# A change to a kernel

A Trainium2 kernel in Tile. Each change is traced through the code before it is run; then its result is given, and at the end why.

## The inputs

From the reference program:

~~~python
D_MODEL = 1024
BATCH = 1
SEQ = 512
DEPTH = 4
DEC_BATCH = 8
DEC_SEQ = 4
PAST_LEN = 4096
PAGE_SIZE = 128
N_MIXERS = 4
N_POOL_L = (DEPTH + 3) // 4
N_CONV_L = (DEPTH + 2) // 4
N_GM_L = (DEPTH + 1) // 4
N_SC_L = DEPTH // 4
POOL_WINDOWS = (2, 4, 8, 16)
N_POOL_GROUPS = len(POOL_WINDOWS)
POOL_GROUP = D_MODEL // N_POOL_GROUPS
POOL_BUF = max(POOL_WINDOWS) - 1
CONV_WIDTH = 31
D_CONV = D_MODEL
CONV_BUF = CONV_WIDTH - 1
CHUNK = 128
D_GM = D_MODEL
N_GM_GROUPS = 4
GM_GROUP = D_GM // N_GM_GROUPS
SC_WIDTH = 3
SC_BUF = SC_WIDTH - 1
D_FF = -(-8 * D_MODEL // (3 * 256)) * 256
EPS = 1e-6
kernel_name = 'hybrid_pool_conv_gmlp_shortconv_decode_step'
_drawn_inputs = setup_inputs
def setup_inputs(seed: int = 0) -> dict:
    key = jax.random.key(seed)
    ks = iter(jax.random.split(key, 40))
    f32 = jnp.float32
    def nrm(shape, scale):
        return jax.random.normal(next(ks), shape, f32) * scale
    def gain(shape):
        return 1.0 + nrm(shape, 0.1)
    D = D_MODEL
    return {
        'x_prompt': nrm((BATCH, SEQ, D), 1.0),
        'x_sample': nrm((DEC_BATCH, DEC_SEQ, D), 1.0),
        'state_pool': nrm((N_POOL_L, DEC_BATCH, POOL_BUF, D), 1.0),
        'state_conv': nrm((N_CONV_L, DEC_BATCH, CONV_BUF, D_CONV), 0.5),
        'state_shortconv': nrm((N_SC_L, DEC_BATCH, SC_BUF, D), 1.0),
        'norm_mix': gain((DEPTH, D)),
        'norm_ffn': gain((DEPTH, D)),
        'norm_final': gain((D,)),
        'pool_w': nrm((N_POOL_L, N_POOL_GROUPS, POOL_GROUP, POOL_GROUP), POOL_GROUP ** -0.5),
        'pool_scale': gain((N_POOL_L, D)),
        'conv_w_in': nrm((N_CONV_L, D, 2 * D_CONV), D ** -0.5),
        'conv_b_in': nrm((N_CONV_L, 2 * D_CONV), 0.02),
        'conv_dw': nrm((N_CONV_L, CONV_WIDTH, D_CONV), CONV_WIDTH ** -0.5),
        'conv_dw_b': nrm((N_CONV_L, D_CONV), 0.02),
        'conv_ln_g': gain((N_CONV_L, D_CONV)),
        'conv_ln_b': nrm((N_CONV_L, D_CONV), 0.02),
        'conv_w_out': nrm((N_CONV_L, D_CONV, D), D_CONV ** -0.5),
        'gm_w_in': nrm((N_GM_L, D, 2 * D_GM), D ** -0.5),
        'gm_ln_g': gain((N_GM_L, D_GM)),
        'gm_ln_b': nrm((N_GM_L, D_GM), 0.02),
        'gm_w_s': nrm((N_GM_L, N_GM_GROUPS, CHUNK, CHUNK), CHUNK ** -0.5),
        'gm_b_s': gain((N_GM_L, N_GM_GROUPS, CHUNK)),
        'gm_w_out': nrm((N_GM_L, D_GM, D), D_GM ** -0.5),
        'sc_w_in': nrm((N_SC_L, D, 3 * D), D ** -0.5),
        'sc_conv': nrm((N_SC_L, SC_WIDTH, D), SC_WIDTH ** -0.5),
        'sc_w_out': nrm((N_SC_L, D, D), D ** -0.5),
        'ffn_w_in': nrm((DEPTH, D, 2 * D_FF), D ** -0.5),
        'ffn_w_out': nrm((DEPTH, D_FF, D), D_FF ** -0.5),
    }
def setup_inputs(seed=0):
    import zlib
    import numpy as np
    out = dict(_drawn_inputs(seed))
    spreads = {}
    factors = {'conv_b_in': 2.752, 'conv_ln_b': 4.567, 'gm_ln_b': 2.86}
    for name, (base, spread) in spreads.items():
        noise = np.random.default_rng([zlib.crc32(name.encode()), seed]).standard_normal(out[name].shape)
        drawn = base * np.exp(spread * noise) if base else spread * noise
        out[name] = __import__('jax').numpy.asarray(drawn.astype(out[name].dtype))
    for name, factor in factors.items():
        out[name] = (out[name] * factor).astype(out[name].dtype)
    return out
~~~

## The kernel

This version passes the check below.

~~~python
from contextlib import ExitStack
import concourse.bass as bass
import concourse.tile as tile
from concourse import mybir
from concourse._compat import with_exitstack
from concourse.masks import make_identity
F32 = mybir.dt.float32
F32R = mybir.dt.float32r
I32 = mybir.dt.int32
AF = mybir.ActivationFunctionType
ALU = mybir.AluOpType
PSUM = bass.MemoryType.PSUM
P = 128
D = 1024
NC = D // P
SEQ = 512
DB, DS = 8, 4
NS = DB * DS
DFF = 2816
NF = DFF // P
HF = NF // 2
DEPTH = 4
EPS = 1e-6
WIN = (2, 4, 8, 16)
PB, CB, SB = 15, 30, 2
CW, SW = 31, 3
CH = 128
NG = 4
HP = SEQ // 2
HW = (HP, HP + NS)
HO = (0, HP)
NT = SEQ + NS
TW = HP + NS
C_MIX = 0
C_FFN = C_MIX + DEPTH * NC
C_FIN = C_FFN + DEPTH * NC
C_PSC = C_FIN + NC
C_CB = C_PSC + NC
C_DW = C_CB + 2 * NC
C_DWB = C_DW + CW * NC
C_LNG = C_DWB + NC
C_LNB = C_LNG + NC
C_SC = C_LNB + NC
N_COL = C_SC + SW * NC
PM = {
    "first": (0, P, P), "same": (512, P, P), "new": (1024, NS, NS),
    "state": (1152, NS, DB * PB), "prev": (1280, 16, P),
}
PM_COLS = 1536
@with_exitstack
def trunk_kernel(
    ctx: ExitStack,
    tc: tile.TileContext,
    xA, xB, xt, xs, g0, pmc, par, st_pool, st_conv, st_sc,
    w_pool, w_cin, w_cout, w_gin, w_gout, w_sin, w_sout, w_fin, w_fout,
    gm_g, gm_b, wsT, wsS, gm_bs,
    o_y, o_pp, o_ps, o_psn, o_cp, o_cs, o_vp, o_vs, o_sp, o_ss,
):
    nc = tc.nc
    A, B = 0, 1
    cp = ctx.enter_context(tc.tile_pool(name="cp", bufs=1))
    ap = ctx.enter_context(tc.tile_pool(name="ap", bufs=NBUF))
    wp = ctx.enter_context(tc.tile_pool(name="wp", bufs=WBUF))
    sp = ctx.enter_context(tc.tile_pool(name="sp", bufs=1))
    pp = ctx.enter_context(tc.tile_pool(name="pp", bufs=8, space=PSUM))
    ctx.enter_context(tc.manual_schedule())
    dve, act, pool = nc.vector, nc.scalar, nc.gpsimd
    def T(name, dt=F32):
        return ap.tile([P, TW], dt, tag="A", name=name)
    def PS(name):
        return pp.tile([P, 512], F32, tag="ps", name=name)
    def b3(v, n=DB):
        return v.rearrange("p (b l) -> p b l", b=n)
    x = [cp.tile([P, NC, HW[h]], F32, tag=f"x{h}", name=f"x{h}") for h in (A, B)]
    colsT = cp.tile([P, N_COL], F32, tag="par", name="colsT")
    cpre = cp.tile([P, NC, CB], F32, tag="cpre", name="cpre")
    ones = cp.tile([P, P], F32, tag="ones", name="ones")
    dve.memset(ones, 1.0)
    def col(i):
        return colsT[:, i : i + 1]
    class Step:
        def __init__(self, loads, mm, evac, flush=False, fill=0.0):
            self.loads, self.mm, self.evac = loads, mm, evac
            self.flush, self.fill = flush, fill
    class Load:
        def __init__(self, src, n, name, share=0):
            self.src, self.n, self.name, self.share = src, n, name, share
            self.raw = self.hi = self.lo = None
        def dma(self):
            self.raw = wp.tile([P, 1024], F32, tag="raw", name=f"raw_{self.name}")[:, : self.n]
            nc.sync.dma_start(self.raw, self.src)
        def split(self):
            n, k = self.n, self.n - self.share
            raw = self.raw
            self.hi = wp.tile([P, 1024], F32R, tag="hi", name=f"hi_{self.name}")[:, :n]
            act.copy(self.hi, raw)
            self.lo = wp.tile([P, 1024], F32R, tag="lo", name=f"lo_{self.name}")[:, :n]
            dve.tensor_sub(self.lo[:, :k], raw[:, :k], self.hi[:, :k].bitcast(F32))
            if self.share:
                pool.tensor_sub(self.lo[:, k:], raw[:, k:], self.hi[:, k:].bitcast(F32))
        def tiles(self):
            for k in range(self.n // P):
                s = slice(k * P, (k + 1) * P)
                yield self.hi[:, s], self.lo[:, s]
    class Stream:
        def __init__(self):
            self.steps, self.loads = [], []
            self.nd = self.ns = 0
            self.pending, self.jobs, self.credit = [], [], 0.0
        def add(self, loads, mm, evac, flush=False, fill=0.0):
            for l in loads:
                if l not in self.loads[-6:]:
                    self.loads.append(l)
            self.steps.append(Step(loads, mm, evac, flush, fill))
        def do(self, fn):
            self.steps.append(fn)
        def job(self, gen):
            self.jobs.append(gen)
        def background(self, budget):
            self.credit = min(self.credit + budget, 2 * budget)
            while self.jobs and self.credit > 0:
                try:
                    v = next(self.jobs[0])
                except StopIteration:
                    self.jobs.pop(0)
                    continue
                if v is None:
                    return
                self.credit -= v
        def drain(self):
            while self.jobs:
                for _ in self.jobs.pop(0):
                    pass
        def advance(self):
            self.pending = [g for g in self.pending if next(g, self) is not self]
        def run(self):
            cur = -1
            for st in self.steps:
                if not isinstance(st, Step):
                    st()
                    continue
                for l in st.loads:
                    cur = max(cur, self.loads.index(l))
                while self.nd < min(cur + 1 + AHEAD, len(self.loads)):
                    self.loads[self.nd].dma()
                    self.nd += 1
                while self.ns < min(cur + 1 + AHEAD, len(self.loads)):
                    self.loads[self.ns].split()
                    self.ns += 1
                while self.nd < min(cur + 1 + AHEAD + WBUF, len(self.loads)):
                    self.loads[self.nd].dma()
                    self.nd += 1
                if st.flush:
                    while self.pending:
                        self.advance()
                ps = st.mm([t for l in st.loads for t in l.tiles()])
                self.advance()
                self.pending.append(st.evac(ps))
                self.background(st.fill)
            while self.pending:
                self.advance()
    S = Stream()
    def mm(wt, acts, halves, name):
        ps = {h: PS(f"ps_{name}_{h}") for h in halves}
        last = len(wt) - 1
        for k, (hi, lo) in enumerate(wt):
            for i, (w, part) in enumerate(((hi, 0), (hi, 1), (lo, 0))):
                for h in halves:
                    nc.tensor.matmul(
                        ps[h][:, : HW[h]],
                        w,
                        acts[h][k][part][:, : HW[h]],
                        start=(k == 0 and i == 0),
                        stop=(k == last and i == 2),
                    )
        return ps
    def rsqrt_(ms, shape_of, mk):
        wi, t = mk("ri"), mk("rt")
        wv, tv = shape_of(wi), shape_of(t)
        dve.tensor_scalar(wv.bitcast(I32), ms.bitcast(I32), 1, None, op0=ALU.logical_shift_right)
        dve.tensor_scalar(wv.bitcast(I32), wv.bitcast(I32), -1, -575186465, op0=ALU.mult, op1=ALU.add)
        for k in (64.0, 16.0, 4.0):
            dve.scalar_tensor_tensor(tv, wv, k, wv, op0=ALU.mult, op1=ALU.mult)
            dve.tensor_mul(tv, tv, ms)
            dve.scalar_tensor_tensor(wv, tv, -3.0, wv, op0=ALU.add, op1=ALU.mult)
        return wi
    def col_rsqrt(acc, h, name):
        w = HW[h]
        ps = PS(f"st_{name}")
        nc.tensor.matmul(ps[:, :w], ones, acc[:, :w], start=True, stop=True)
        ms = T(f"ms_{name}")
        dve.tensor_scalar(ms[:, :w], ps[:, :w], 1.0 / D, EPS, op0=ALU.mult, op1=ALU.add)
        return rsqrt_(ms[:, :w], lambda t: t[:, :w], lambda n: T(f"{n}_{name}"))
    class Norm:
        def __init__(self, gcol, name):
            self.g, self.name = gcol, name
            self.acc = [None, None]
            self.hs = [[None] * NC, [None] * NC]
            self.r = [None, None]
            self.sq = {}
        def square(self, h, c):
            w = HW[h]
            q = self.sq[h, c] = T(f"sq_{self.name}_{h}_{c}")
            act.activation(q[:, :w], x[h][:, c, :], AF.Square)
        def add_square(self, h, c, eng):
            w = HW[h]
            q = self.sq.pop((h, c))
            if c == 0:
                self.acc[h] = q
            else:
                eng.tensor_add(self.acc[h][:, :w], self.acc[h][:, :w], q[:, :w])
        def hi(self, h, c):
            t = T(f"hH_{self.name}_{h}_{c}", F32R)
            act.activation(t[:, : HW[h]], x[h][:, c, :], AF.Identity, scale=col(self.g + c))
            self.hs[h][c] = (t, None)
        def lo(self, h, c):
            w = HW[h]
            hi = self.hs[h][c][0]
            t = T(f"hL_{self.name}_{h}_{c}", F32R)
            dve.scalar_tensor_tensor(
                t[:, :w], x[h][:, c, :], col(self.g + c), hi[:, :w].bitcast(F32),
                op0=ALU.mult, op1=ALU.subtract,
            )
            self.hs[h][c] = (hi, t)
        def finish(self, h):
            if self.r[h] is None:
                self.r[h] = col_rsqrt(self.acc[h], h, f"{self.name}_{h}")
    def feed(n, hcs, eng):
        for h, c in hcs:
            n.hi(h, c)
        for h, c in hcs:
            n.square(h, c)
        yield
        for h, c in hcs:
            n.lo(h, c)
        for h, c in hcs:
            n.add_square(h, c, eng)
    def split(src, w, name):
        hi = T(f"H_{name}", F32R)
        lo = T(f"L_{name}", F32R)
        act.copy(hi[:, :w], src)
        return hi, lo
    def split_lo(parts, src, w, eng):
        hi, lo = parts
        eng.tensor_sub(lo[:, :w], src, hi[:, :w].bitcast(F32))
    def add_x(ps, h, c):
        w = HW[h]
        dve.tensor_add(x[h][:, c, :], ps[:, :w], x[h][:, c, :])
    def cols_of(src, name, share):
        return [Load(src[:, i], 1024, f"{name}_{i}", share) for i in range(2)]
    def ffn(layer, n, nxt, halves=(0, 1), rel=False, fill=(0.0, 0.0), tail=0):
        eng = pool if rel else dve
        hn = "".join(map(str, halves))
        for pi, (j0, j1) in enumerate(((0, HF), (HF, NF))):
            K = j1 - j0
            acts = [[None] * K, [None] * K]
            sil = {}
            def gate_evac(ps, j):
                for h in halves:
                    n.finish(h)
                for h in halves:
                    w = HW[h]
                    t = sil[j, h] = T(f"t_{layer}_{j}_{h}")
                    dve.tensor_mul(t[:, :w], ps[h][:, :w], n.r[h][:, :w])
                    act.activation(t[:, :w], t[:, :w], AF.Silu)
                yield
            def up_evac(ps, j, acts, j0):
                q = {}
                for h in halves:
                    w = HW[h]
                    q[h] = T(f"q_{layer}_{j}_{h}")
                    dve.tensor_mul(q[h][:, :w], ps[h][:, :w], n.r[h][:, :w])
                for h in halves:
                    w = HW[h]
                    t = sil.pop((j, h))
                    eng.tensor_mul(q[h][:, :w], q[h][:, :w], t[:, :w])
                    acts[h][j - j0] = split(q[h][:, :w], w, f"p_{layer}_{j}_{h}")
                yield
                for h in halves:
                    w = HW[h]
                    split_lo(acts[h][j - j0], q[h][:, :w], w, eng)
            for j in range(j0, j1):
                lg, lu = cols_of(w_fin[layer, j], f"fi{layer}_{j}_{hn}", 320 if rel else 0)
                S.add([lg], lambda wt, j=j: mm(wt, n.hs, halves, f"g{layer}_{j}"),
                      lambda ps, j=j: gate_evac(ps, j), flush=(j == j0), fill=fill[0])
                S.add([lu], lambda wt, j=j: mm(wt, n.hs, halves, f"u{layer}_{j}"),
                      lambda ps, j=j, acts=acts, j0=j0: up_evac(ps, j, acts, j0), fill=fill[0])
            def out_evac(ps, m, hs, last):
                for h in hs:
                    add_x(ps[h], h, m)
                if last and layer + 1 < DEPTH:
                    yield from feed(nxt, [(h, m) for h in hs], eng)
                elif last:
                    for h in hs:
                        nxt.square(h, m)
                    yield
                    for h in hs:
                        nxt.add_square(h, m, eng)
                yield
            ks = (j0 + (K + 1) // 2, j1)
            lds = []
            for m in range(NC):
                src = w_fout[layer, m]
                nm = f"fo{layer}_{pi}_{m}_{hn}"
                lds.append([
                    Load(src[:, a * P : b * P], (b - a) * P, f"{nm}_{a}", 192 if rel else 0)
                    for a, b in ((j0, ks[0]), ks)
                ])
            seq = [(m, halves) for m in range(NC)]
            if pi == 1 and tail:
                seq = [(m, halves) for m in range(NC - tail)]
                seq += [(m, (h,)) for h in halves for m in range(NC - tail, NC)]
            for i, (m, hs) in enumerate(seq):
                S.add(lds[m],
                      lambda wt, m=m, hs=hs, acts=acts: mm(wt, acts, hs, f"o{layer}_{pi}_{m}"),
                      lambda ps, m=m, hs=hs, last=(pi == 1): out_evac(ps, m, hs, last),
                      flush=(i == 0), fill=fill[1])
    def out_proj(src, acts, n, name, halves=(0, 1), rel=False, fill=0.0, between=None):
        hn = "".join(map(str, halves))
        eng = pool if rel else dve
        def evac(ps, m):
            for h in halves:
                add_x(ps[h], h, m)
            yield from feed(n, [(h, m) for h in halves], eng)
        for q in range(NC // 2):
            for i, l in enumerate(cols_of(src[q], f"{name}_{q}_{hn}", 320 if rel else 0)):
                m = 2 * q + i
                S.add([l], lambda wt, m=m: mm(wt, acts, halves, f"{name}_{m}"),
                      lambda ps, m=m: evac(ps, m), flush=(m == 0), fill=fill)
                if between:
                    between(m)
    blocks = [(A, 0, P), (A, P, P), (B, 0, P), (B, P, P), (B, HP, NS)]
    consts = cp.tile([P, PM_COLS], F32, tag="consts", name="pm")
    def pm(g, kind):
        o, n, _ = PM[kind]
        return consts[:, o + g * n : o + (g + 1) * n]
    def q4(t):
        return [t[:, 256 * g : 256 * (g + 1)] for g in range(NG)]
    ht = []
    t = wp.tile([P, 1024], F32, tag="hi", name="ht_0")
    nc.sync.dma_start(t, xt[0])
    ht.append(q4(t))
    ht.append([T(f"ht_1_{g}") for g in range(NG)])
    for g in range(NG):
        act.dma_start(ht[1][g][:, :256], q4(xt[1])[g])
    gBt = wp.tile([P, 1024], F32, tag="lo", name="gB")
    nc.sync.dma_start(gBt, g0.partition_broadcast(P)[:, 0, :])
    gB = q4(gBt)
    act.dma_start(consts, pmc)
    wpool = [Load(w_pool[:, i], 1024, f"pool{i}") for i in range(2)]
    for l in wpool:
        l.dma()
    nc.sync.dma_start(x[A], xA)
    act.dma_start(colsT, par)
    for b in (2, 3):
        ht.append([T(f"ht_{b}_{g}") for g in range(NG)])
        for g in range(NG):
            act.dma_start(ht[b][g][:, :256], q4(xt[b])[g])
    ht.append([T(f"ht_4_{g}") for g in range(NG)])
    stt = [T(f"stp_{g}") for g in range(NG)]
    for g in range(NG):
        pool.dma_start(ht[4][g][:NS, :256], q4(xs)[g])
        pool.dma_start(stt[g][: DB * PB, :256], q4(st_pool)[g])
    nf0 = Norm(C_FFN, "f0")
    def pool_half(h):
        w = HW[h]
        bl = [b for b in range(5) if blocks[b][0] == h]
        nb = len(bl)
        mv = sp.tile([P, nb, 2], F32, tag=f"pmv{h}", name=f"pmv{h}")
        dve.memset(mv, 1.0)
        for i, b in enumerate(bl):
            n = blocks[b][2]
            st = sp.tile([P, NG, 6], F32, tag=f"pst{b}", name=f"pst{b}")
            for g in range(NG):
                dve.bn_stats(out=st[:n, g, :], in_=ht[b][g][:n, :256])
            dve.bn_aggr(out=mv[:n, i, :], in_=st[:n])
            yield 1.4
        ms = sp.tile([P, nb], F32, tag=f"pms{h}", name=f"pms{h}")
        dve.tensor_mul(ms, mv[:, :, 0], mv[:, :, 0])
        dve.scalar_tensor_tensor(ms, ms, EPS, mv[:, :, 1], op0=ALU.add, op1=ALU.add)
        rs = rsqrt_(ms, lambda t: t, lambda n: sp.tile([P, nb], F32, tag=f"p{n}{h}", name=f"p{n}{h}"))
        yield 2.5
        for g in range(NG):
            for i, b in enumerate(bl):
                n = blocks[b][2]
                v = ht[b][g][:n, :256]
                dve.scalar_tensor_tensor(
                    v, v, rs[:n, i : i + 1], gB[g][:n, :256], op0=ALU.mult, op1=ALU.mult
                )
                gs = slice(256 * g, 256 * (g + 1))
                if b == 3:
                    nc.sync.dma_start(o_pp[:, gs], v[P - PB :])
                if b == 4:
                    nc.sync.dma_start(o_psn[:, gs], v)
            yield 1.0
        dact = [None] * NC
        def means(c):
            g = c // 2
            pd = PS(f"pd_{h}_{c}")
            mms = []
            for b in bl:
                _, o, n = blocks[b]
                if n == P:
                    mms.append((ht[b], P, o, P, pm(g, "first" if b == 0 else "same"), True))
                    if b > 0:
                        mms.append((ht[b - 1], P, o, 16, pm(g, "prev"), False))
                else:
                    mms.append((ht[b], NS, o, NS, pm(g, "new")[:NS], True))
                    mms.append((stt, DB * PB, o, NS, pm(g, "state")[: DB * PB], False))
            for i, (t, k, o, n, rhs, start) in enumerate(mms):
                nc.tensor.matmul(
                    pd[:, o : o + n], t[g][:k, (c % 2) * P : (c % 2 + 1) * P], rhs,
                    start=start, stop=(i + 1 == len(mms) or mms[i + 1][5]),
                )
            return pd
        def dsplit(c, pd):
            dact[c] = split(pd[:, :w], w, f"d_{h}_{c}")
            split_lo(dact[c], pd[:, :w], w, dve)
        def project(c):
            g = c // 2
            src = wpool[g // 2]
            wt = []
            for k in range(2):
                s = slice((g % 2) * 512 + k * 256 + (c % 2) * P, (g % 2) * 512 + k * 256 + (c % 2 + 1) * P)
                wt.append((src.hi[:, s], src.lo[:, s]))
            return mm(wt, {h: dact[2 * g : 2 * g + 2]}, (h,), f"pw_{c}")[h]
        def residual(c, ps):
            dve.scalar_tensor_tensor(
                x[h][:, c, :], ps[:, :w], col(C_PSC + c), x[h][:, c, :], op0=ALU.mult, op1=ALU.add
            )
            return feed(nf0, [(h, c)], pool)
        pend = []
        for c in range(0, NC, 2):
            pds = [means(c), means(c + 1)]
            yield None
            for i in range(2):
                dsplit(c + i, pds[i])
                yield 0.5
        if h == A:
            for l in wpool:
                l.split()
        prev = None
        for c in range(0, NC, 2):
            pss = [project(c), project(c + 1)]
            yield None
            fs = [residual(c, pss[0]), residual(c + 1, pss[1])]
            for f in fs:
                next(f)
            yield 0.8
            for f in fs:
                next(f, None)
            yield 0.8
    S.do(lambda: [None for _ in pool_half(A)])
    def load_b():
        act.dma_start(x[B], xB)
        act.dma_start(o_ps, st_pool.rearrange("(b l) d -> b l d", b=DB)[:, DS:, :])
        S.job(pool_half(B))
    S.do(load_b)
    n1 = Norm(C_MIX + NC, "n1")
    ffn(0, nf0, n1, (A,), fill=FILL0)
    S.do(S.drain)
    ext = [[None] * NC, [None] * NC]
    cv = [[None] * NC, [None] * NC]
    accm = [None, None]
    cact = [[None] * NC, [None] * NC]
    LS = CB + DS
    def conv_in(h, fill):
        w = HW[h]
        sig, exts = {}, {}
        def gate_evac(ps, c):
            n1.finish(h)
            t = sig[c] = T(f"ct_{h}_{c}")
            dve.tensor_mul(t[:, :w], ps[h][:, :w], n1.r[h][:, :w])
            act.activation(t[:, :w], t[:, :w], AF.Sigmoid, bias=col(C_CB + NC + c))
            yield
        def a_mm(wt, c):
            e = ext[h][c] = T(f"ce_{h}_{c}")
            if h == A:
                pool.memset(e[:, :CB], 0.0)
            else:
                pool.tensor_copy(e[:, :CB], cpre[:, c, :])
                es = exts[c] = T(f"cs_{c}")
                nc.sync.dma_start(es[:, : DB * LS], st_conv[c])
            return mm(wt, n1.hs, (h,), f"ca_{c}")
        def a_evac(ps, c):
            e = ext[h][c]
            q = T(f"cq_{h}_{c}")
            t = sig.pop(c)
            dve.tensor_mul(q[:, :w], ps[h][:, :w], n1.r[h][:, :w])
            ba = col(C_CB + c)
            ev = None
            if h == B:
                ev = b3(exts[c][:, : DB * LS])
                dve.scalar_tensor_tensor(
                    ev[:, :, CB:], b3(q[:, HP:w]), ba, b3(t[:, HP:w]), op0=ALU.add, op1=ALU.mult
                )
            dve.scalar_tensor_tensor(
                e[:, CB : CB + HP], q[:, :HP], ba, t[:, :HP], op0=ALU.add, op1=ALU.mult
            )
            if h == A:
                pool.tensor_copy(cpre[:, c, :], e[:, HP : HP + CB])
            else:
                nc.sync.dma_start(o_cp[:, c, :], e[:, HP : HP + CB])
                nc.sync.dma_start(o_cs[:, c], ev[:, :, DS:])
            S.job(conv_taps(h, c, e, ev))
            if c == NC - 1:
                S.job(conv_norm(h))
            yield
        for c in range(NC):
            la, lg = cols_of(w_cin[c], f"ci{c}_{h}", 320)
            S.add([lg], lambda wt, c=c: mm(wt, n1.hs, (h,), f"cg_{c}"),
                  lambda ps, c=c: gate_evac(ps, c), flush=(c == 0), fill=fill)
            S.add([la], lambda wt, c=c: a_mm(wt, c), lambda ps, c=c: a_evac(ps, c), fill=fill)
    def conv_taps(h, c, e, ev):
        w = HW[h]
        cc = cv[h][c] = T(f"cc_{h}_{c}")
        c2 = T(f"c2_{h}_{c}")
        outs = (cc[:, :HP], c2[:, :HP])
        prs = []
        if ev is not None:
            for t in range(DS):
                pr = T(f"cw_{c}_{t}")
                pv = b3(pr[:, : DB * CW])
                taps = colsT[:, C_DW + c : C_DW + CW * NC : NC].unsqueeze(1).to_broadcast([P, DB, CW])
                pool.tensor_mul(pv, ev[:, :, t : t + CW], taps)
                prs.append(pv)
        for k in range(CW):
            o = outs[k % 2]
            wk = col(C_DW + k * NC + c)
            src = e[:, k : k + HP]
            if k == 0:
                dve.tensor_scalar(o, src, wk, col(C_DWB + c), op0=ALU.mult, op1=ALU.add)
            elif k == 1:
                dve.tensor_scalar(o, src, wk, None, op0=ALU.mult)
            else:
                dve.scalar_tensor_tensor(o, src, wk, o, op0=ALU.mult, op1=ALU.add)
            if k % 2:
                yield 0.8
        if ev is not None:
            for t, pv in enumerate(prs):
                so = b3(cc[:, HP:w])[:, :, t : t + 1]
                dve.tensor_reduce(so, pv, axis=mybir.AxisListType.X, op=ALU.add)
            pool.tensor_scalar(cc[:, HP:w], cc[:, HP:w], col(C_DWB + c), None, op0=ALU.add)
            yield 1.2
        dve.tensor_add(outs[0], outs[0], outs[1])
        if c == 0:
            accm[h] = T(f"cm_{h}")
            act.copy(accm[h][:, :w], cc[:, :w])
        else:
            pool.tensor_add(accm[h][:, :w], accm[h][:, :w], cc[:, :w])
        yield 0.7
    def conv_norm(h):
        w = HW[h]
        yield None
        pm_ = PS(f"cmean_{h}")
        nc.tensor.matmul(pm_[:, :w], ones, accm[h][:, :w], start=True, stop=True)
        yield None
        mu = T(f"cmu_{h}")
        dve.tensor_scalar(mu[:, :w], pm_[:, :w], 1.0 / D, None, op0=ALU.mult)
        av = T(f"cva_{h}")
        sq = []
        for c in range(NC):
            cc = cv[h][c][:, :w]
            dve.tensor_sub(cc, cc, mu[:, :w])
            s = av if c == 0 else T(f"csq_{h}_{c}")
            act.activation(s[:, :w], cc, AF.Square)
            if c:
                pool.tensor_add(av[:, :w], av[:, :w], s[:, :w])
            yield 0.4
        yield None
        yield None
        rs = col_rsqrt(av, h, f"cln_{h}")
        yield 5.0
        for c in range(NC):
            cc = cv[h][c][:, :w]
            dve.tensor_mul(cc, cc, rs[:, :w])
            act.activation(cc, cc, AF.Silu, bias=col(C_LNB + c), scale=col(C_LNG + c))
            cact[h][c] = split(cc, w, f"cn_{h}_{c}")
            yield 0.4
            if c:
                split_lo(cact[h][c - 1], cv[h][c - 1][:, :w], w, dve)
                yield 0.4
        split_lo(cact[h][NC - 1], cv[h][NC - 1][:, :w], w, dve)
    nf1 = Norm(C_FFN + NC, "f1")
    n2 = Norm(C_MIX + 2 * NC, "n2")
    conv_in(A, FILLZ)
    ffn(0, nf0, n1, (B,), rel=True, fill=FILLR)
    S.do(S.drain)
    conv_in(B, FILLZ)
    out_proj(w_cout, cact, nf1, "co", (A,), rel=True, fill=FILLZ)
    ffn(1, nf1, n2, (A,), rel=True, fill=FILLR)
    S.do(S.drain)
    out_proj(w_cout, cact, nf1, "co", (B,))
    ffn(1, nf1, n2, (B,))
    gk = {}
    def gm_consts():
        k = cp.tile([P, PM_COLS], F32, tag="consts", name="gk")
        ws = k[:, :512].rearrange("p (g t) -> p g t", g=NG)
        bs = k[:, 512:1024].rearrange("p (g t) -> p g t", g=NG)
        wss = k[:NS, 1024:1152].rearrange("p (g t) -> p g t", g=NG)
        ident = k[:, 1152:1280]
        make_identity(nc, ident)
        nc.sync.dma_start(ws, wsT)
        nc.sync.dma_start(wss, wsS)
        nc.sync.dma_start(bs, gm_bs.partition_broadcast(P))
        for g in range(NG):
            for w_, n in ((ws, CH), (wss, NS)):
                pool.affine_select(
                    out=w_[:, g, :], in_=w_[:, g, :], pattern=[[1, n]],
                    compare_op=ALU.is_ge, fill=0.0, base=0, channel_multiplier=-1,
                )
        gk.update(ws=ws, bs=bs, wss=wss, ident=ident)
        for nm, src in (("g", gm_g), ("b", gm_b)):
            gk["ln" + nm] = []
            for g in range(NG):
                t = T(f"ln{nm}{g}")
                nc.sync.dma_start(t[:, :256], q4(src)[g].partition_broadcast(P)[:, 0, :])
                gk["ln" + nm].append(t)
    S.do(gm_consts)
    vT = [[None] * NG for _ in blocks]
    bst = [sp.tile([P, NG, 6], F32, tag=f"bst{b}", name=f"bst{b}") for b in range(5)]
    uu = [[None] * NC, [None] * NC]
    vf = [[None] * NC, [None] * NC]
    gact = [[None] * NC, [None] * NC]
    def gm_evac(ps, m):
        for h in (A, B):
            n2.finish(h)
        for h in (A, B):
            w = HW[h]
            t = T(f"gt_{m}_{h}")
            dve.tensor_mul(t[:, :w], ps[h][:, :w], n2.r[h][:, :w])
            act.activation(t[:, :w], t[:, :w], AF.Gelu_apprx_tanh)
            if m < NC:
                vf[h][m] = t
            else:
                uu[h][m - NC] = t
        yield
        if m < NC and m % 2:
            q = m // 2
            pts = {}
            for bb in ((0, 1), (2, 3), (4,)):
                pt = PS(f"vt_{q}_{bb[0]}")
                for j, b in enumerate(bb):
                    h, o, n = blocks[b]
                    pts[b] = pt[:n, j * 256 : (j + 1) * 256]
                    for i in range(2):
                        nc.tensor.transpose(
                            pts[b][:, i * P : (i + 1) * P], vf[h][2 * q + i][:, o : o + n], gk["ident"]
                        )
            yield
            for b, (h, o, n) in enumerate(blocks):
                v = vT[b][q] = T(f"vT_{b}_{q}")
                act.copy(v[:n, :256], pts[b])
            for b, (h, o, n) in enumerate(blocks):
                dve.bn_stats(out=bst[b][:n, q, :], in_=vT[b][q][:n, :256])
            if q == NG - 1:
                S.job(gm_norm())
    def gm_norm():
        mv = sp.tile([P, 5, 2], F32, tag="mv", name="mv")
        dve.memset(mv, 1.0)
        for b, (h, o, n) in enumerate(blocks):
            dve.bn_aggr(out=mv[:n, b, :], in_=bst[b][:n])
        ms = sp.tile([P, 5], F32, tag="gms", name="gms")
        dve.tensor_scalar(ms, mv[:, :, 1], EPS, None, op0=ALU.add)
        rs = rsqrt_(ms, lambda t: t, lambda n: sp.tile([P, 5], F32, tag=f"g{n}", name=f"g{n}"))
        yield 3.0
        for g in range(NG):
            for b, (h, o, n) in enumerate(blocks):
                v = vT[b][g][:n, :256]
                dve.tensor_scalar(
                    v, v, mv[:n, b, 0:1], rs[:n, b : b + 1], op0=ALU.subtract, op1=ALU.mult
                )
            yield 1.5
            for b, (h, o, n) in enumerate(blocks):
                v = vT[b][g][:n, :256]
                (pool if b in (0, 2) else dve).tensor_mul(v, v, gk["lng"][g][:n, :256])
            yield 1.1
            for b, (h, o, n) in enumerate(blocks):
                v = vT[b][g][:n, :256]
                (pool if b in (0, 2) else dve).tensor_add(v, v, gk["lnb"][g][:n, :256])
                if b == 3:
                    nc.sync.dma_start(o_vp[:, g * 256 : (g + 1) * 256], v)
                if b == 4:
                    nc.sync.dma_start(o_vs[:, g * 256 : (g + 1) * 256], v)
            yield 1.1
    def mix_mm(c, h):
        g = c // 2
        pmx = PS(f"mix_{c}_{h}")
        for b, (hb, o, n) in enumerate(blocks):
            if hb == h:
                nc.tensor.matmul(
                    pmx[:, o : o + n], vT[b][g][:n, (c % 2) * P : (c % 2 + 1) * P],
                    gk["ws"][:, g, :] if n == P else gk["wss"][:, g, :], start=True, stop=True,
                )
        return pmx
    def mix_evac(pmx, c, h):
        g = c // 2
        w = HW[h]
        y = T(f"gy_{c}_{h}")
        bs = gk["bs"]
        dve.tensor_add(
            b3(y[:, :HP], 2), b3(pmx[:, :HP], 2), bs[:, g : g + 1, :].to_broadcast([P, 2, CH])
        )
        if h == B:
            dve.tensor_add(
                b3(y[:, HP:w]), b3(pmx[:, HP:w]), bs[:, g : g + 1, :DS].to_broadcast([P, DB, DS])
            )
        dve.tensor_mul(y[:, :w], y[:, :w], uu[h][c][:, :w])
        gact[h][c] = split(y[:, :w], w, f"gy_{c}_{h}")
        return y
    def mix_evacs(pss, hs, c):
        ys = {h: mix_evac(pss[h], c, h) for h in hs}
        yield
        for h in hs:
            split_lo(gact[h][c], ys[h][:, : HW[h]], HW[h], pool if h == A else dve)
    def mix_step(c, hs=(0, 1)):
        S.add([], lambda wt: {h: mix_mm(c, h) for h in hs}, lambda ps: mix_evacs(ps, hs, c), flush=False)
    nf2 = Norm(C_FFN + 2 * NC, "f2")
    for q in range(NC):
        for i, l in enumerate(cols_of(w_gin[q], f"gi{q}", 0)):
            m = 2 * q + i
            S.add([l], lambda wt, m=m: mm(wt, n2.hs, (A, B), f"gv_{m}"),
                  lambda ps, m=m: gm_evac(ps, m), flush=(m == 0), fill=4.5)
            if m == 2 * NC - 3:
                S.do(S.drain)
            if m >= 2 * NC - 2:
                for c in range(4 * i, 4 * i + 4):
                    mix_step(c, (A,))
    out_proj(w_gout, gact, nf2, "go", (A,), between=lambda m: mix_step(m, (B,)))
    out_proj(w_gout, gact, nf2, "go", (B,))
    n3 = Norm(C_MIX + 3 * NC, "n3")
    ffn(2, nf2, n3)
    r2 = [None, None]
    sext = [[None] * NC, [None] * NC]
    sexs = [None] * NC
    sconv = [[None] * NC, [None] * NC]
    sact = [[None] * NC, [None] * NC]
    sgate = {}
    LS3 = SB + DS
    def cg_evac(ps, c):
        for h in (A, B):
            n3.finish(h)
            w = HW[h]
            if c == 0:
                r2[h] = T(f"r2_{h}")
                dve.tensor_mul(r2[h][:, :w], n3.r[h][:, :w], n3.r[h][:, :w])
            t = sgate[h] = T(f"st_{h}_{c}")
            dve.tensor_mul(t[:, :w], ps[h][:, :w], r2[h][:, :w])
        yield
    def xv_mm(wt, c):
        for h in (A, B):
            e = sext[h][c] = T(f"se_{h}_{c}")
            if h == A:
                pool.memset(e[:, :SB], 0.0)
        es = sexs[c] = T(f"ss_{c}")
        nc.sync.dma_start(es[:, : DB * LS3], st_sc[c])
        return mm(wt, n3.hs, (A, B), f"sx_{c}")
    def taps3(out, view, c):
        dve.tensor_scalar(out, view(0), col(C_SC + c), None, op0=ALU.mult)
        for k in range(1, SW):
            dve.scalar_tensor_tensor(
                out, view(k), col(C_SC + k * NC + c), out, op0=ALU.mult, op1=ALU.add
            )
    def xv_evac(ps, c):
        for h in (A, B):
            dve.tensor_mul(sext[h][c][:, SB : SB + HP], ps[h][:, :HP], sgate[h][:, :HP])
        w = HW[B]
        ev = b3(sexs[c][:, : DB * LS3])
        dve.tensor_mul(ev[:, :, SB:], b3(ps[B][:, HP:w]), b3(sgate[B][:, HP:w]))
        pool.tensor_copy(sext[B][c][:, :SB], sext[A][c][:, HP : HP + SB])
        nc.sync.dma_start(o_sp[:, c, :], sext[B][c][:, HP : HP + SB])
        nc.sync.dma_start(o_ss[:, c], ev[:, :, DS:])
        yield
        for h in (A, B):
            y = sconv[h][c] = T(f"sy_{h}_{c}")
            taps3(y[:, :HP], lambda k: sext[h][c][:, k : k + HP], c)
        taps3(b3(y[:, HP:w]), lambda k: ev[:, :, k : k + DS], c)
    def bg_evac(ps, c):
        ts = {}
        for h in (A, B):
            w = HW[h]
            t = ts[h] = T(f"sg_{h}_{c}")
            dve.tensor_mul(t[:, :w], ps[h][:, :w], n3.r[h][:, :w])
        for h in (A, B):
            w = HW[h]
            t = ts[h]
            dve.tensor_mul(t[:, :w], t[:, :w], sconv[h][c][:, :w])
            sact[h][c] = split(t[:, :w], w, f"sy_{h}_{c}")
        yield
        for h in (A, B):
            split_lo(sact[h][c], ts[h][:, : HW[h]], HW[h], dve)
    for c in range(NC):
        lc, lx = cols_of(w_sin[c], f"si{c}", 0)
        S.add([lc], lambda wt, c=c: mm(wt, n3.hs, (A, B), f"sc_{c}"),
              lambda ps, c=c: cg_evac(ps, c), flush=(c == 0))
        S.add([lx], lambda wt, c=c: xv_mm(wt, c), lambda ps, c=c: xv_evac(ps, c))
        if c % 2 == 1:
            for i, l in enumerate(cols_of(w_sin[NC + c // 2], f"sb{c}", 0)):
                S.add([l], lambda wt, cb=c - 1 + i: mm(wt, n3.hs, (A, B), f"sbg_{cb}"),
                      lambda ps, cb=c - 1 + i: bg_evac(ps, cb))
    nf3 = Norm(C_FFN + 3 * NC, "f3")
    out_proj(w_sout, sact, nf3, "so")
    nl = Norm(C_FIN, "nl")
    ffn(3, nf3, nl, tail=2)
    S.run()
    for h in (A, B):
        nl.finish(h)
        w = HW[h]
        for c in range(NC):
            y = T(f"y_{h}_{c}")
            dve.scalar_tensor_tensor(
                y[:, :w], x[h][:, c, :], col(C_FIN + c), nl.r[h][:, :w], op0=ALU.mult, op1=ALU.mult
            )
            (nc.sync if c % 2 else act).dma_start(o_y[c, :, HO[h] : HO[h] + w], y[:, :w])
WBUF = 4
AHEAD = 3
NBUF = 110
FILL0 = (1.5, 2.0)
FILLZ = 1.5
FILLR = (1.6, 2.2)
_OUTS = [
    (NC, P, NT), (PB, D), (DB, PB - DS, D), (NS, D), (P, NC, CB), (P, NC, DB, CB),
    (CH, D), (NS, D), (P, NC, SB), (P, NC, DB, SB),
]
def _pool_matrix():
    import numpy as np
    out = np.zeros((P, PM_COLS), np.float32)
    s, t = np.arange(P)[:, None], np.arange(P)[None, :]
    for g, win in enumerate(WIN):
        same = ((s <= t) & (t - s < win)) / win - (s == t)
        first = ((s <= t) & (t - s < win)) / np.minimum(win, t + 1) - (s == t)
        prev = (t + P - s < win) / win
        b, e = s // DS, t // DS
        new = ((b == e) & (s <= t) & (t - s < win)) / win - (s == t)
        state = ((s // PB == e) & (t % DS + PB - s % PB < win)) / win
        for name, m in (("same", same), ("first", first), ("prev", prev), ("new", new), ("state", state)):
            o, n, rows = PM[name]
            out[:rows, o + g * n : o + (g + 1) * n] = m[:rows, :n]
    return out
def _layout(i):
    import numpy as np
    a = {k: np.asarray(v) for k, v in i.items()}
    c = np.ascontiguousarray
    xt = np.concatenate([a["x_prompt"].reshape(SEQ, D), a["x_sample"].reshape(NS, D)], 0)
    fm = xt.T.reshape(NC, P, NT).transpose(1, 0, 2)
    def cols(m):
        m = m.reshape(-1, NC, P)
        return m.transpose(2, 0, 1).reshape(P, -1)
    par = np.concatenate(
        [
            cols(a["norm_mix"]), cols(a["norm_ffn"]), cols(a["norm_final"]), cols(a["pool_scale"]),
            cols(a["conv_b_in"]), cols(a["conv_dw"]), cols(a["conv_dw_b"]), cols(a["conv_ln_g"]),
            cols(a["conv_ln_b"]), cols(a["sc_conv"]),
        ],
        1,
    )
    def state(s, n):
        s = np.concatenate([s[0], np.zeros((DB, DS, D), s.dtype)], 1)
        return c(s.transpose(2, 0, 1).reshape(NC, P, DB * (n + DS)))
    def units(w, order):
        M = w.shape[1]
        t = w.reshape(NC, P, M // P, P)[:, :, order, :]
        t = t.reshape(NC, P, len(order) // 2, 2, P)
        return c(t.transpose(2, 1, 3, 0, 4).reshape(len(order) // 2, P, 2, 1024))
    pair = lambda n: [k * n + j for j in range(n) for k in range(2)]
    w_pool = a["pool_w"][0].reshape(NG, 2, P, 256).transpose(2, 0, 1, 3).reshape(P, 2, 1024)
    gin = list(range(NC, 2 * NC)) + list(range(NC))
    sin = [o for j in range(NC) for o in (NC + j, 2 * NC + j)] + list(range(NC))
    w_fin = np.stack([units(a["ffn_w_in"][l], pair(NF)) for l in range(DEPTH)])
    fo = a["ffn_w_out"].reshape(DEPTH, NF, P, NC, P)
    w_fout = fo.transpose(0, 3, 2, 1, 4).reshape(DEPTH, NC, P, NF * P)
    ws = a["gm_w_s"][0]
    wsT = ws.transpose(2, 0, 1)
    wsS = np.zeros((DB, DS, NG, DB, DS), ws.dtype)
    for b in range(DB):
        wsS[b, :, :, b, :] = ws[:, :DS, :DS].transpose(2, 0, 1)
    ident = list(range(NC))
    return dict(
        xA=c(fm[:, :, :HP]), xB=c(fm[:, :, HP:]), xt=c(xt[:SEQ].reshape(SEQ // P, P, D)), xs=c(xt[SEQ:]), g0=a["norm_mix"][:1], pmc=_pool_matrix(), par=c(par),
        st_pool=a["state_pool"].reshape(DB * PB, D), st_conv=state(a["state_conv"], CB),
        st_sc=state(a["state_shortconv"], SB),
        w_pool=c(w_pool), w_cin=units(a["conv_w_in"][0], pair(NC)),
        w_cout=units(a["conv_w_out"][0], ident), w_gin=units(a["gm_w_in"][0], gin),
        w_gout=units(a["gm_w_out"][0], ident), w_sin=units(a["sc_w_in"][0], sin),
        w_sout=units(a["sc_w_out"][0], ident), w_fin=c(w_fin), w_fout=c(w_fout),
        gm_g=a["gm_ln_g"], gm_b=a["gm_ln_b"], wsT=c(wsT), wsS=c(wsS.reshape(NS, NG, NS)),
        gm_bs=a["gm_b_s"][0],
    )
def kernel(**inputs):
    import numpy as np
    import concourse.bacc as _bacc
    import concourse.tile as _tile
    from concourse import mybir as _mybir
    from concourse.bass_utils import run_bass_kernel_spmd as _run
    laid = _layout(inputs)
    nc = _bacc.Bacc("TRN2", target_bir_lowering=False, num_devices=1)
    arrays, args = {}, []
    for name, v in laid.items():
        arrays[f"in_{name}"] = v
        args.append(nc.dram_tensor(f"in_{name}", v.shape, _mybir.dt.from_np(v.dtype), kind="ExternalInput").ap())
    for i, shape in enumerate(_OUTS):
        args.append(nc.dram_tensor(f"out_{i}", shape, F32, kind="ExternalOutput").ap())
    with _tile.TileContext(nc) as tc:
        trunk_kernel(tc, *args)
    r = _run(nc, [arrays], core_ids=[0])
    y, pp, ps, psn, cp, cs, vp, vs, sp, ss = (r.results[0][f"out_{i}"] for i in range(len(_OUTS)))
    y = y.reshape(D, NT).T
    c = np.ascontiguousarray
    def pst(t):
        return c(t.transpose(2, 1, 0).reshape(1, 1, -1, D))
    def sst(t):
        return c(t.transpose(2, 3, 1, 0).reshape(1, DB, -1, D))
    return (
        c(y[:SEQ].reshape(1, SEQ, D)), c(y[SEQ:].reshape(DB, DS, D)), pp.reshape(1, 1, PB, D), np.concatenate([ps, psn.reshape(DB, DS, D)], 1)[None], pst(cp), sst(cs),
        vp.reshape(1, 1, CH, D), vs.reshape(1, DB, DS, D), pst(sp), sst(ss),
    )
~~~

## The check

Each version is built for the chip and then run in the instruction-level simulator with its race detector on. The run must end, and the outputs must be finite and agree with the reference within bounds. A version can fail by a data race, a semaphore race, a deadlock, NaN or inf, wrong values, a read of memory that it has not written, or a refusal by the build. The simulator fills memory that was never written with NaN and refuses most reads of bytes that still belong to an earlier tile. Tile gives a tile its slot at its first write; tiles of one tag take their slots in the order in which the code first writes them, while other ready work may be reordered; a deadlock over slots is found when the kernel is built.

## Change 1, to the kernel above

~~~diff
--- before.py
+++ after.py
@@ -60,7 +60,7 @@
     A, B = 0, 1
     cp = ctx.enter_context(tc.tile_pool(name="cp", bufs=1))
     ap = ctx.enter_context(tc.tile_pool(name="ap", bufs=NBUF))
-    wp = ctx.enter_context(tc.tile_pool(name="wp", bufs=WBUF))
+    wp = ctx.enter_context(tc.tile_pool(name="wp", bufs=1))
     sp = ctx.enter_context(tc.tile_pool(name="sp", bufs=1))
     pp = ctx.enter_context(tc.tile_pool(name="pp", bufs=8, space=PSUM))
     ctx.enter_context(tc.manual_schedule())
@@ -87,14 +87,15 @@
             self.src, self.n, self.name, self.share = src, n, name, share
             self.raw = self.hi = self.lo = None
         def dma(self):
-            self.raw = wp.tile([P, 1024], F32, tag="raw", name=f"raw_{self.name}")[:, : self.n]
+            self.raw = wp.tile([P, 1024], F32, tag="raw", name=f"raw_{self.name}", bufs=NRAW)[:, : self.n]
             nc.sync.dma_start(self.raw, self.src)
-        def split(self):
+        def high(self):
+            self.hi = wp.tile([P, 1024], F32R, tag="hi", name=f"hi_{self.name}", bufs=AHI + 1)[:, : self.n]
+            act.copy(self.hi, self.raw)
+        def low(self):
             n, k = self.n, self.n - self.share
             raw = self.raw
-            self.hi = wp.tile([P, 1024], F32R, tag="hi", name=f"hi_{self.name}")[:, :n]
-            act.copy(self.hi, raw)
-            self.lo = wp.tile([P, 1024], F32R, tag="lo", name=f"lo_{self.name}")[:, :n]
+            self.lo = wp.tile([P, 1024], F32R, tag="lo", name=f"lo_{self.name}", bufs=ALO + 1)[:, :n]
             dve.tensor_sub(self.lo[:, :k], raw[:, :k], self.hi[:, :k].bitcast(F32))
             if self.share:
                 pool.tensor_sub(self.lo[:, k:], raw[:, k:], self.hi[:, k:].bitcast(F32))
@@ -105,7 +106,7 @@
     class Stream:
         def __init__(self):
             self.steps, self.loads = [], []
-            self.nd = self.ns = 0
+            self.nd = self.nh = self.nl = 0
             self.pending, self.jobs, self.credit = [], [], 0.0
         def add(self, loads, mm, evac, flush=False, fill=0.0):
             for l in loads:
@@ -133,23 +134,31 @@
                     pass
         def advance(self):
             self.pending = [g for g in self.pending if next(g, self) is not self]
+        def fetch(self, cur):
+            end = len(self.loads)
+            hi, lo = min(cur + 1 + AHI, end), min(cur + 1 + ALO, end)
+            while self.nl < lo or self.nh < hi:
+                if self.nl < self.nh and self.nl < lo:
+                    self.loads[self.nl].low()
+                    self.nl += 1
+                    continue
+                while self.nd < min(self.nl + NRAW, end):
+                    self.loads[self.nd].dma()
+                    self.nd += 1
+                self.loads[self.nh].high()
+                self.nh += 1
+            while self.nd < min(self.nl + NRAW, end):
+                self.loads[self.nd].dma()
+                self.nd += 1
         def run(self):
             cur = -1
             for st in self.steps:
                 if not isinstance(st, Step):
                     st()
                     continue
-                for l in st.loads:
-                    cur = max(cur, self.loads.index(l))
-                while self.nd < min(cur + 1 + AHEAD, len(self.loads)):
-                    self.loads[self.nd].dma()
-                    self.nd += 1
-                while self.ns < min(cur + 1 + AHEAD, len(self.loads)):
-                    self.loads[self.ns].split()
-                    self.ns += 1
-                while self.nd < min(cur + 1 + AHEAD + WBUF, len(self.loads)):
-                    self.loads[self.nd].dma()
-                    self.nd += 1
+                if st.loads:
+                    cur = max(cur, self.loads.index(st.loads[0]))
+                self.fetch(cur)
                 if st.flush:
                     while self.pending:
                         self.advance()
@@ -337,17 +346,18 @@
     def q4(t):
         return [t[:, 256 * g : 256 * (g + 1)] for g in range(NG)]
     ht = []
-    t = wp.tile([P, 1024], F32, tag="hi", name="ht_0")
+    t = wp.tile([P, 1024], F32, tag="hi", name="ht_0", bufs=AHI + 1)
     nc.sync.dma_start(t, xt[0])
     ht.append(q4(t))
     ht.append([T(f"ht_1_{g}") for g in range(NG)])
     for g in range(NG):
         act.dma_start(ht[1][g][:, :256], q4(xt[1])[g])
-    gBt = wp.tile([P, 1024], F32, tag="lo", name="gB")
+    gBt = wp.tile([P, 1024], F32, tag="lo", name="gB", bufs=ALO + 1)
     nc.sync.dma_start(gBt, g0.partition_broadcast(P)[:, 0, :])
     gB = q4(gBt)
     act.dma_start(consts, pmc)
     wpool = [Load(w_pool[:, i], 1024, f"pool{i}") for i in range(2)]
+    wps = {}
     for l in wpool:
         l.dma()
     nc.sync.dma_start(x[A], xA)
@@ -418,11 +428,8 @@
             split_lo(dact[c], pd[:, :w], w, dve)
         def project(c):
             g = c // 2
-            src = wpool[g // 2]
-            wt = []
-            for k in range(2):
-                s = slice((g % 2) * 512 + k * 256 + (c % 2) * P, (g % 2) * 512 + k * 256 + (c % 2 + 1) * P)
-                wt.append((src.hi[:, s], src.lo[:, s]))
+            s = slice((c % 2) * P, (c % 2 + 1) * P)
+            wt = [[t[:, s] for t in wps[g, k]] for k in range(2)]
             return mm(wt, {h: dact[2 * g : 2 * g + 2]}, (h,), f"pw_{c}")[h]
         def residual(c, ps):
             dve.scalar_tensor_tensor(
@@ -437,8 +444,11 @@
                 dsplit(c + i, pds[i])
                 yield 0.5
         if h == A:
-            for l in wpool:
-                l.split()
+            for g in range(NG):
+                for k in range(2):
+                    v = wpool[g // 2].raw[:, (g % 2) * 512 + k * 256 : (g % 2) * 512 + (k + 1) * 256]
+                    wps[g, k] = split(v, 256, f"wp_{g}_{k}")
+                    split_lo(wps[g, k], v, 256, dve)
         prev = None
         for c in range(0, NC, 2):
             pss = [project(c), project(c + 1)]
@@ -812,9 +822,8 @@
                 y[:, :w], x[h][:, c, :], col(C_FIN + c), nl.r[h][:, :w], op0=ALU.mult, op1=ALU.mult
             )
             (nc.sync if c % 2 else act).dma_start(o_y[c, :, HO[h] : HO[h] + w], y[:, :w])
-WBUF = 4
-AHEAD = 3
-NBUF = 110
+NRAW, AHI, ALO = 4, 4, 3
+NBUF = 104
 FILL0 = (1.5, 2.0)
 FILLZ = 1.5
 FILLR = (1.6, 2.2)
~~~

### Trace

1. The diff, in order.
   - `wp` default `bufs` goes to 1; tags raw, hi and lo get 4 (`NRAW`), 5 (`AHI + 1`) and 4 (`ALO + 1`).
   - `split` becomes `high` (ACT copy) and `low` (DVE/Pool subtract).
   - Counter `ns` becomes `nh` and `nl`.
   - New `fetch`; `run` takes `cur` from `st.loads[0]` only.
   - `ht_0` and `gB` carry the per-tag `bufs`.
   - `wps`: the pool weights are split into 16 tag-A tiles, and `project` reads those.
   - `NBUF` goes from 110 to 104; `WBUF` and `AHEAD` vanish.

2. Names. `WBUF` was read in the `wp` line and in `run`; `AHEAD` only in `run`. All those lines are replaced. `NRAW, AHI, ALO` are module globals set before `kernel` is called. No `.split()` call on a `Load` survives. Every tile of a tag names the same `bufs`, so no tag falls back to 1.

3. Space. An A tile is 288 × 4 = 1152 B; six fewer give back 6912 B. `wp` goes from 12 × 4096 to 13 × 4096, which adds 4096 B. The partition total falls by 2816 B from a version that fitted.

4. `fetch` by hand at cur = 0, many loads: lo = 4, hi = 5.
   - nl = nh = 0: raws 0–3 are fetched, then `high(0)`, then `low(0)` since nl < nh.
   - Then raw 4, `high(1)`, `low(1)`, and so on to `low(3)`; nl = 4 stops lows.
   - nh = 4 < 5: raws up to 7 are fetched, `high(4)`, end.
   
   Does `high(nh)` ever run before its raw? When it runs, nh = nl, and `nd` has just been taken to nl + 4 or the end. Raw i reuses the slot of raw i−4, whose `low` is already written. At a middle trip cur rises by 1: `low(cur+3)`, then `high(cur+4)`, each with its raw in hand. At the end both bounds clip to `end`, and the last lows follow the last highs.

5. Are 5 hi slots and 4 lo slots enough? Live hi are cur…cur+4, exactly 5; live lo are cur…cur+3, exactly 4. The slot refilled is that of load cur−1, whose matmuls were written in an earlier step.

6. Two-load steps (FFN output) use L and L+1 while cur = L. `low(L+1)` is within L+3 and `high(L+1)` within L+4, so both exist before `tiles()` is read. The next step has cur = L+2 and refills the slots of L and L+1, both finished.

7. Does the tail re-read evicted weights? With `tail=2`, steps are (6,A), (7,A), (6,B), (7,B) over loads X…X+3. At (7,A), cur = X+2, and a longer list would refill X's slots. `tail` is passed only by `ffn(3, nf3, nl, tail=2)`, the last adder of loads, so the list ends at X+3. `if l not in self.loads[-6:]` keeps the second pass from adding them again, and `max` keeps cur. Nothing is evicted.

8. Steps without loads (`mix_step`) skip the index and call `fetch` with the old cur, when all bounds are already met.

9. Pool weights. Packed offset is g·512 + k·256 + column, in half g // 2. The slice `(g % 2) * 512 + k * 256` of `wpool[g // 2].raw` agrees, and `project` cuts columns (c % 2)·128 as before. `split` writes hi from raw, `split_lo` writes lo; widths are 256 of 288. Both are filled in half A before any `project`, and half B runs later. The engines and dtypes are those of the former split. The two pool raws are read only here, so loads 2 and 3 may then take their slots.

10. `ht_0` holds a hi slot; loads 0–3 take the other four and load 4 reuses it. Block 0 is read only by half A (`ht[b - 1]` for b = 2 is `ht[1]`), so it is free by then.

11. `gB` holds a lo slot and is read again in `pool_half(B)`, a background job written after step 0. `low(3)`, written in `fetch(0)`, needs that slot. Is this a deadlock? In strict written order on VectorE it would be.
    
    Other ready work may be reordered, though, and the reads of `gB` need only `ht` tiles in place and `sp` tiles `mv`, `st`, `ms`, `rs` with their own tags. None needs a new A, lo or PSUM tile, or load 3.
    
    The earlier version confirms that this is tolerated: `gB` and two pool lo tiles held 3 of 4 slots, and four lows were written at cur = 0, with three of them waiting on half B. Now only one waits, and on work free of the loads. No cycle closes.

12. Does tag A run short with 16 `wps` tiles and 104 slots? 
    - Near the start of half B: about 20 ht/state tiles, 16 `wps`, 16 `nf0` parts for A, up to 22 activation parts, about 10 temporaries: about 85. `dact` grows as ht groups die, and `nf0` parts for B replace `dact` and `wps`.
    - Gating phases of `ffn(2)`: 32 norm parts + 44 activation parts + about 10 = 86; `n3` parts come only after `nf2` parts are dead.
    - Gated-MLP: 32 + 20 + 16 + 8 plus temporaries, about 80–85. Short conv: 32 + 32 + about 18.
    - Conv with `ffn(0)` on B: 16 + 22 + 8 + 8 + 16 plus temporaries, in the 80s to low 90s.
    
    These are estimates, but each stays under 104.

13. Arithmetic is unchanged: the same hi/lo split, the same three products, `start` and `stop` untouched. ACT's copy still precedes the subtract by a tile dependency, which Tile turns into a wait.

14. Weighing. The riskiest access is `low(3)` on `gB`'s slot. Step 11 takes it to be closed by the readers of `gB` being in-place `scalar_tensor_tensor` work that depends on no load. The next risk is tag-A pressure with six slots fewer, where the estimate leaves more than ten spare. Slot counts match the look-ahead exactly, and two-load steps are covered. A pass is forecast; if it fails, a slot deadlock is likeliest.

Verdict before the run: it passes the check (chance of passing: 83 in 100).

### Result

The version passed the check.

## Why change 1 passed

A near version deadlocked:

~~~text
DeadlockException: Deadlock detected!
Tile lo_fo3_1_7_01_17_25993 (needed by I-25994, InstTensorTensor from kernel.py::99) is waiting for a slot of tag 'lo' of pool 'wp' (bufs=3); all of that tag's slots are held by lo_fo3_1_6_01_11_25905, lo_fo3_1_6_01_17_25909, lo_fo3_1_7_01_11_25989.
If the tiles on a line above must be live at the same time, raise bufs= for their tag or give some of them another tag.
  line 912, in kernel: with _tile.TileContext(nc) as tc:
~~~

From that version to this one:

~~~diff
--- before.py
+++ after.py
@@ -157,6 +157,6 @@
                     st()
                     continue
-                for l in st.loads:
-                    cur = max(cur, self.loads.index(l))
+                if st.loads:
+                    cur = max(cur, self.loads.index(st.loads[0]))
                 self.fetch(cur)
                 if st.flush:
@@ -823,6 +823,6 @@
             )
             (nc.sync if c % 2 else act).dma_start(o_y[c, :, HO[h] : HO[h] + w], y[:, :w])
-NRAW, AHI, ALO = 4, 3, 2
-NBUF = 110
+NRAW, AHI, ALO = 4, 4, 3
+NBUF = 104
 FILL0 = (1.5, 2.0)
 FILLZ = 1.5
~~~

The FFN output with `tail=2` ends in steps (6,A), (7,A), (6,B), (7,B) over four loads. Loads 6 are read by (6,A) and again by (6,B), while (7,A) between them reads both loads 7. So all four `lo` tiles must be live at once.

`ALO = 3` with `bufs=ALO + 1` gives four slots. The list also ends with these loads, so nothing further asks for a slot.

The near version has `ALO` at 2, hence `bufs=3` as the message states. Its holders are the two `fo3_1_6` lows and `lo_fo3_1_7_01_11`; the waiter is `lo_fo3_1_7_01_17`. Likely cycle: (7,A)'s matmuls need the waiting tile, a slot frees only after (6,B)'s matmuls read loads 6, and these come after (7,A) on TensorE, which `tc.manual_schedule()` keeps in written order.

Taking `cur` from `st.loads[0]` only delays the request: at (7,A) the fourth low is wanted anyway. That line alone, with three slots, should still deadlock (not run). The kernel before the change had `WBUF = 4` for this tag.

The rule, slots at least equal to tiles live together, comes from the message; the live set comes from the code.

On a chip. No chip run of this version is shown, and a pass in the simulator leaves that open.

The trace in hindsight. The forecast was right. Step 7 decided it: it walked the interleaved tail and found loads X to X+3 kept, resting on step 5's four `lo` slots. It asked about eviction by later loads and did not say outright that four live lows fill exactly four slots, which is where the near version broke. Step 14 ranked `gB`'s slot first instead.

One claim of step 11 does not hold: `low(3)` does not need the slot of `gB` in particular, since any free slot of the tag serves. Load 0's `lo` slot frees after step 0's matmuls, which read load 0 and parts written before `fetch(0)` but not `low(3)`, so strict written order on VectorE would not deadlock there. For the same reason the earlier version's three lows did not have to wait on half B. The other steps hold, except that step 14's first risk rests on the same claim of step 11. Recounted: 6 × 1152 = 6912 B, less 4096 B, leaves 2816 B; fetch(0) reaches low 3, high 4, raw 7.

Step 11 assumed reordering on VectorE and step 12 estimated the tag-A population; the pass shows that neither led to a deadlock, not that such reordering took place.

To carry over. When a change resizes a look-ahead ring of weight tiles, count the tiles live together in any interleaved or revisited step order, not only per step, and compare that with the tag's slots.
